# A change to a kernel

A Trainium2 kernel in Tile. Each change is traced through the code before it is run; then its result is given, and at the end why.

## The inputs

From the reference program:

~~~python
D_MODEL = 1024
BATCH = 1
SEQ = 1024
DEPTH = 2
GRID_W = 64
N_MIXERS = 2
NA_HEADS = 16
NA_HEAD_DIM = D_MODEL // NA_HEADS
NA_KH = 8
NA_KW = 16
DA_HEADS = 8
DA_HEAD_DIM = D_MODEL // (2 * DA_HEADS)
Q_BLOCK = 128
T5_BUCKETS = 32
T5_MAX_DIST = 128
D_FF = 2816
CONV_WIDTH = 3
PLE_DIM = 256
N_NORMS = 5
N_A_LAYERS = (DEPTH + 1) // 2
N_B_LAYERS = DEPTH // 2
EPS = 1e-6
kernel_name = "hybrid_natten_diffattn_convglu_encoder"
_drawn_inputs = setup_inputs
def setup_inputs(seed: int = 0) -> dict:
    key = jax.random.key(seed)
    ks = jax.random.split(key, 20)
    f32 = jnp.float32
    D, F = D_MODEL, D_FF
    nrm = lambda k, s: jax.random.normal(k, s, f32)
    return {
        'x': nrm(ks[0], (BATCH, SEQ, D)),
        'p': nrm(ks[1], (DEPTH, BATCH, SEQ, PLE_DIM)),
        'norm_g': 1.0 + 0.05 * nrm(ks[2], (DEPTH, N_NORMS, D)),
        'na_w_qkv': nrm(ks[3], (N_A_LAYERS, D, 3 * D)) * D ** -0.5,
        'na_rpb': 0.1 * nrm(ks[4], (N_A_LAYERS, NA_HEADS, 2 * NA_KH - 1, 2 * NA_KW - 1)),
        'na_w_o': nrm(ks[5], (N_A_LAYERS, D, D)) * D ** -0.5,
        'da_w_qkv': nrm(ks[6], (N_B_LAYERS, D, 3 * D)) * D ** -0.5,
        'da_lambda': 0.1 * nrm(ks[7], (N_B_LAYERS, 4, DA_HEAD_DIM)),
        'da_subln_g': 1.0 + 0.05 * nrm(ks[8], (N_B_LAYERS, 2 * DA_HEAD_DIM)),
        'da_w_o': nrm(ks[9], (N_B_LAYERS, D, D)) * D ** -0.5,
        't5_table': 0.1 * nrm(ks[10], (T5_BUCKETS, DA_HEADS)),
        'ffn_w_in': nrm(ks[11], (DEPTH, D, 2 * F)) * D ** -0.5,
        'ffn_conv_w': nrm(ks[12], (DEPTH, CONV_WIDTH, F)) * CONV_WIDTH ** -0.5,
        'ffn_conv_b': 0.02 * nrm(ks[13], (DEPTH, F)),
        'ffn_w_out': nrm(ks[14], (DEPTH, F, D)) * F ** -0.5,
        'ple_w_gate': nrm(ks[15], (DEPTH, D, D)) * D ** -0.5,
        'ple_w_proj': nrm(ks[16], (DEPTH, PLE_DIM, D)) * PLE_DIM ** -0.5,
    }
def setup_inputs(seed=0):
    import zlib
    import numpy as np
    out = dict(_drawn_inputs(seed))
    spreads = {}
    factors = {'t5_table': 3.679, 'ffn_conv_b': 3.834}
    for name, (base, spread) in spreads.items():
        noise = np.random.default_rng([zlib.crc32(name.encode()), seed]).standard_normal(out[name].shape)
        drawn = base * np.exp(spread * noise) if base else spread * noise
        out[name] = __import__('jax').numpy.asarray(drawn.astype(out[name].dtype))
    for name, factor in factors.items():
        out[name] = (out[name] * factor).astype(out[name].dtype)
    return out
~~~

## The kernel

This version passes the check below. Parts that the changes do not touch are left out, as marked.

~~~python
import math
from contextlib import ExitStack
import concourse.bass as bass
import concourse.tile as tile
from concourse import mybir
from concourse._compat import with_exitstack
F32 = mybir.dt.float32
F32R = mybir.dt.float32r
AF = mybir.ActivationFunctionType
ALU = mybir.AluOpType
PSUM = bass.MemoryType.PSUM
DRAM = bass.MemoryType.DRAM
ENG = mybir.EngineType
P = 128
D = 1024
SEQ = 1024
NT = SEQ // P
KT = D // P
# ... lines 19 to 21 left out
KEYS = 3 * P
# ... lines 23 to 29 left out
RPITCH = 31
CW = 31 * RPITCH
RW = 1440
FW = 2 * SEQ - 1
TW = FW - P + 1
BIG = 1e30
class Begun:
    def __init__(self, trunk, layer, X):
        self.trunk, self.layer, self.X = trunk, layer, X
        self.A = [trunk.weights_of(layer, 0)]
        self.o = [{k: trunk.operand(self.A[0][k]) for k in ("A11", "A12")}, {}]
        self.begun = []
    def weight(self, f, k):
        self.o[f][k] = self.trunk.operand(self.A[f][k])
    def weights(self):
        k = self.trunk
        k.spare = k.page(k.r1, "r1", (P, 8, 512))
        self.S = k.spare[:, :4].rearrange("p (f s) (k n) -> p f s k n", f=2, k=4)
        self.A.append(k.weights_of(self.layer, 1, k.spare[:, 6:].rearrange("p a (k n) -> p (a k) n", k=4)))
        self.weight(1, "A11")
    def one(self, f):
        k = self.trunk
        ps = k.bank(k.pj)
        k.product(ps, self.o[f]["A11"], self.X["B11"], True)
        self.begun.append([self.A[f], self.S[:, f], ps, k.spare[:, 4 + f], None, None])
    def copy(self, f):
        ps, p1 = self.begun[f][2:4]
        self.trunk.nc.scalar.activation(p1, ps, AF.Copy)
    def two(self, f):
        self.trunk.product(self.begun[f][2], self.o[f]["A12"], self.X["B21"], False)
    def sum1(self, f):
        A, S = self.A[f], self.S[:, f]
        self.trunk.nc.vector.tensor_tensor(out=S[:, 0], in0=A["A21"], in1=A["A22"], op=ALU.add)
    def sum2(self, f):
        A, S = self.A[f], self.S[:, f]
        self.trunk.nc.vector.tensor_tensor(out=S[:, 1], in0=S[:, 0], in1=A["A11"], op=ALU.subtract)
    def high(self, f, s):
        k = self.trunk
        o = k.page(k.ws, "ws", (P, 2, 4, P), F32R)
        k.high(self.S[:, f, s], o[:, 0])
        self.begun[f][5 - s] = o
# ... lines 71 to 76 stand in the diff
        self.i, self.out, self.taps = ins, out, taps or {}
        pool = lambda name, bufs, **k: ctx.enter_context(tc.tile_pool(name=name, bufs=bufs, reuse_waits="tile", **k))
        self.const = pool("const", 1)
        self.small = pool("small", 4)
        self.raw = pool("raw", 3)
        self.ws = pool("ws", 4)
        self.r1 = pool("r1", 4)
        self.r2 = pool("r2", 4)
        self.pj = pool("pj", 2, space=PSUM)
        self.tr = pool("tr", 2, space=PSUM)
        self.dram = pool("dram", 1, space=DRAM)
        self.n = 0
    def uid(self, s):
        self.n += 1
        return f"{s}_{self.n}"
    def page(self, pool, tag, shape=(P, D), dt=F32, **k):
        return pool.tile(list(shape), dt, tag=tag, name=self.uid(tag), **k)
    def col(self, tag):
        return self.small.tile([P, 1], F32, tag=tag, name=self.uid(tag))
    def bank(self, pool=None):
        return (pool or self.tr).tile([P, 512], F32, tag="b1", name=self.uid("b1"))
    def scratch(self, name, shape):
        if name in self.taps:
            return self.taps[name]
        return self.dram.tile(list(shape), F32, tag=name, name=name)
    def high(self, src, hi):
        return self.nc.scalar.activation(hi, src, AF.Copy).ins
    def low(self, src, hi, lo):
        return self.nc.vector.tensor_tensor(out=lo, in0=src, in1=hi.bitcast(F32), op=ALU.subtract).ins
    def split(self, src, hi, lo, scale=None):
        nc = self.nc
        if scale is None:
            return self.high(src, hi), self.low(src, hi, lo)
        nc.scalar.activation(hi, src, AF.Copy, scale=scale)
        nc.vector.scalar_tensor_tensor(
            out=lo, in0=src, scalar=scale, in1=hi.bitcast(F32), op0=ALU.mult, op1=ALU.subtract
        )
    def behind(self, later, first):
        why = mybir.DependencyInfo(mybir.DependencyClass.NoSync, mybir.DependencyReason.DATA)
        for a in later:
            for b in first:
                if a.engine == b.engine:
                    self.tc.add_manual_dep(a, b.name, why, reason="order")
    def load_split(self, src, shape=(P, D), dst=None, scale=None):
        raw = self.page(self.raw, "raw", shape)
        self.asked = self.nc.sync.dma_start(raw, src).ins
# ... lines 123 to 126 left out
        self.did = self.split(raw, hi, lo, scale)
        return hi, lo
    def mm3(self, out, sta, mov, first, last, onto=False):
        mm = self.nc.tensor.matmul
        mm(out, sta[0], mov[0], start=first, stop=False, skip_group_check=onto)
        mm(out, sta[0], mov[1], start=False, stop=False, skip_group_check=onto)
        mm(out, sta[1], mov[0], start=False, stop=last, skip_group_check=onto)
    def rstd(self, src, junk, tag="ss"):
        ss = self.col(tag)
        self.squared = self.nc.scalar.activation(junk, src, AF.Square, scale=D**-0.5, accum_out=ss).ins
        self.nc.vector.tensor_single_scalar(out=ss, in_=ss, scalar=EPS, op=ALU.add)
# ... lines 138 to 147 left out
    def transposed(self, h, put, pool=None, groups=(0, 1)):
        for g in groups:
            put(g, self.turned(h, g, pool))
# ... lines 151 to 201 left out
    def put_hT(self, hT, t, unblock=False):
        def put(g, ps):
            hi, lo = hT[0][g], hT[1][g]
            if unblock:
                v = lambda a: a.rearrange("p k (r c i) -> p k r c i", r=ROWS, c=NB)[:, :, :, t, :]
                self.split(ps.rearrange("p k (r i) -> p k r i", r=ROWS), v(hi), v(lo))
            else:
                self.split(ps, hi[:, :, t * P : t * P + P], lo[:, :, t * P : t * P + P])
# ... lines 210 to 212 left out
    def proj(self, w, hT, dst, tb, a=0, b=512):
        for kt in range(KT):
            self.mm3(
                dst[:, a:b], (w[0][:, kt, :], w[1][:, kt, :]), self.hT_of(hT, kt, slice(tb * 512 + a, tb * 512 + b)),
                kt == 0, kt == KT - 1,
            )
            yield
    def project(self, w, hT, dst, tb, a=0, b=512):
        for _ in self.proj(w, hT, dst, tb, a, b):
            pass
    def wblock(self, src):
        return self.load_split(src, (P, KT, P))
    def first_weights(self, layer):
        W = self.i["qkv"][layer]
        return self.wblock(W[KT]), self.wblock(W[0])
    def head_pages(self):
        A, B = (self.page(self.r2, "r2", (P, 4, SEQ), F32R) for _ in range(2))
        return [A[:, 0], A[:, 1]], [A[:, 2], A[:, 3]], [B[:, 0], B[:, 1]], B
    own = [slice(0, 64), slice(64, 128)]
    def put_keys(self, ps, s, KH, KL, maps=(0, 1)):
# ... lines 233 to 249 left out
    def qkv_stream(self, layer, hT, x, first, mid):
        nc = self.nc
        W = self.i["qkv"][layer]
        if layer == 0:
            begun, wv = first
        else:
            wk, wq = first
        values = lambda: None
        for j in range(KT):
            if layer == 1:
                A = self.page(self.r2, "r2", (P, 4, SEQ), F32R)
            else:
                Q, KH, KL, B = self.head_pages() if j else begun
# ... lines 263 to 273 left out
            def queries(tb):
                s = slice(tb * 512, tb * 512 + 512)
                ps = self.bank(self.pj)
                for kt, _ in enumerate(self.proj(wq, hT, ps, tb)):
                    if j == 0 and tb == 0:
                        mid(kt)
                    yield
                if layer == 1:
                    self.split(ps, A[:, 0, s], A[:, 1, s], -0.125)
                else:
                    self.put_queries(ps, s, Q)
            if j or layer:
                yield from keys(0)
                if j == 0:
                    yield from queries(0)
                yield from keys(1)
                wv = self.wblock(W[2 * KT + j])
                if j > 0:
                    yield from queries(0)
                yield from queries(1)
            self.qk[j] = (Q, KH, KL) if layer == 0 else A
            if j == KT - 1:
                emb = self.embeddings(layer)
                next(emb)
            if j + 1 < KT:
                wk = self.wblock(W[KT + j + 1])
                if layer == j == 0:
                    self.behind(self.did, self.entered)
            if layer == 0:
                v = B[:, 2:4].rearrange("p a (t m w) -> p (a t) m w", t=4, m=2)
                def put(g, t):
                    o, t = v[:, 4 * g : 4 * g + 4], t.rearrange("p k (m w) -> p k m w", m=2)
                    self.split(t, o[:, :, :, 0:64], o[:, :, :, 64:128])
            else:
                v = self.page(x, "v", (P, KT, P))
                def put(g, t):
                    nc.scalar.activation(v[:, 4 * g : 4 * g + 4], t, AF.Copy)
            vT = self.page(self.raw, "raw")
            tables = self.da_tables() if j == layer == 0 else None
            for tb in range(2):
                ps = self.bank(self.pj)
                for kt, _ in enumerate(self.proj(wv, hT, ps, tb)):
                    if tables and tb == 0 and kt > 3:
                        next(tables)
                    if tb == 1 and kt == (4, 7)[layer]:
                        self.transposed(vT, put, groups=(0,))
                        self.v[2 * j] = v
                    yield
                nc.scalar.activation(vT[:, tb * 512 : tb * 512 + 512], ps, AF.Copy)
            if j + 1 < KT:
                wq = self.wblock(W[j + 1])
            if layer == 0:
                if j == 0:
                    self.lam()
                self.da_skew(j)
            def values(j=j, v=v, vT=vT, put=put):
                self.transposed(vT, put, groups=(1,))
                self.v[2 * j + 1] = v
        yield
        values()
        self.last_rows(layer)
        yield from emb
# ... lines 336 to 356 stand in the diff
        f = R.rearrange("q w -> (q w)")
        dst = bass.AP(f.tensor, f.offset + 8 * RPITCH, [[CI * RW + RPITCH, ROWS], [RW + 1, CI], [1, 465]])
        nc.sync.dma_start(dst, self.i["na_rpb"][h].partition_broadcast(P))
        S = self.page(x, "shift", (P, 16, RPITCH), bufs=1)
        o = 15 * RPITCH + 7
        nc.sync.dma_start(S.rearrange("p a b -> p (a b)")[:, 0 : CW - o], R[:, o:CW])
        B = self.page(x, "bias", (P, 896))
        for a, nb, k0 in ((0, 3, 0), (384, 2, 8), (640, 2, 0)):
            v = lambda w: w[:, a : a + nb * P].rearrange("p (b r i) -> p b r i", b=nb, r=ROWS)
            s = S[:, :, k0 : k0 + nb * CI].rearrange("p r (b i) -> p b r i", b=nb)
            nc.gpsimd.tensor_tensor(out=v(B), in0=v(self.mask), in1=s, op=ALU.subtract)
        return B
    def softmax_pre(self, s, bias, e):
        nc = self.nc
        mn = self.col("mn")
        nc.vector.tensor_tensor_reduce(
            out=e, in0=s, in1=bias, scale=1.0, scalar=3e38, op0=ALU.add, op1=ALU.min, accum_out=mn
# ... lines 374 to 377 left out
    def na_scores(self, x, n):
# ... lines 379 to 381 left out
        Q, KH, KL = self.qk[j]
        if g == 0:
            self.bias = self.na_bias(x, 2 * j + m)
        E = self.page(x, "E", (P, 2, KEYS))
        first = []
        for u in range(2):
# ... lines 388 to 390 left out
            first.append(k0)
            ba = 384 if c == 0 else 640 if c == NB - 1 else 0
            s = self.ps.tile([P, 512], F32, tag="s", name=self.uid("s"))
            q, ks = Q[m][:, c * P : c * P + P], slice(k0 * P, k1 * P)
            mm(s[:, :nk], q, KH[m][:, ks], start=True, stop=False)
            mm(s[:, :nk], q, KL[m][:, ks], start=False, stop=True)
            e = E[:, u, :nk]
# ... lines 398 to 402 left out
        if g > 0:
            blocks.append((2 * g - 1, 0))
        if g < 3:
            blocks.append((2 * g + 2, 1))
        self.chunk[n] = E, first, blocks
    def na_turn(self, x, n, g):
        E, first, blocks = self.chunk[n]
        t = self.bank()
        part = blocks[4 * g : 4 * g + 4]
        for i, (kb, u) in enumerate(part):
            ka = (kb - first[u]) * P
            self.nc.tensor.transpose(t[:, i * P : i * P + P], E[:, u, ka : ka + P], self.ident)
        c = n % 4 * 2
        places = [3 * kb + c + u - kb + 1 for kb, u in part]
# ... lines 417 to 420 left out
    def na_values(self, x, n, oT):
# ... lines 422 to 434 left out
        for i, (kb, c, w) in enumerate(steps):
            out, at = o[:, c % 4 * P : (c % 4 + w) * P], 3 * kb + c - kb + 1
# ... lines 437 to 452 left out
    def na(self, hT, oT, first, mid):
        nc = self.nc
        N = 4 * N_HEADS
        with self.tc.tile_pool(name="xa0", bufs=2, reuse_waits="tile") as x, \
# ... lines 457 to 473 left out
            self.tick(3 / 6)
            for n in range(N + 2):
# ... lines 476 to 478 left out
                if n - 2 == N - 9:
                    self.jobs[:0] = self.after_values
                    self.after_values = []
                self.tick(0.3)
                if n + 1 < N:
                    self.need(self.qk, (n + 1) // 8)
                    self.na_scores(x, n + 1)
                self.tick(0.3)
                if n < N:
                    self.na_turn(x, n, 0)
                self.tick(0.2)
                if n < N:
                    self.na_turn(x, n, 1)
                self.tick(0.2)
            self.drain()
    def da_tables(self):
        nc = self.nc
        t = self.page(self.r2, "r2", (32, 2, 2048))
# ... lines 497 to 500 left out
        for c in range(4):
            s = slice(c * 512, min(c * 512 + 512, FW))
            ps = self.bank()[:D_HEADS, : s.stop - s.start]
            nc.tensor.matmul(ps, tab, hot[:, s], start=True, stop=True)
            nc.scalar.activation(f[:, s], ps, AF.Copy)
            if c < 3:
                yield
        self.t5 = self.dram.tile([D_HEADS, FW], F32, tag="t5f", name="t5f")
        nc.sync.dma_start(self.t5, f)
        self.skewed = []
        yield
    def da_skew(self, h):
        W = FW + P
        R = self.dram.tile([P, W], F32, tag=f"t5s{h}", name=f"t5s{h}")
        flat = R.rearrange("q w -> (q w)")
        dst = bass.AP(flat.tensor, flat.offset, [[W + 1, P], [1, FW]])
        copy = self.nc.sync.dma_start(dst, self.t5[h].partition_broadcast(P)).ins
        self.behind([copy], [self.asked])
        self.skewed.append(R)
    def da_scores(self, x, n):
        nc = self.nc
        h, t = n // NT, n % NT
        A = self.qk[h]
        if t == 0:
            self.T = self.page(x, "T", (P, TW))
            nc.sync.dma_start(self.T, self.skewed[h][:, P - 1 : P - 1 + TW])
        s = [self.ps.tile([P, 1024], F32, tag="s", name=self.uid("s")) for _ in range(2)]
        q = slice(t * P, t * P + P)
        for half in range(2):
            w = slice(half * 512, half * 512 + 512)
            for z, (a, b) in enumerate(((0, 2), (0, 3), (1, 2))):
                for m in range(2):
# ... lines 533 to 539 stand in the diff
        c = self.col("c")
        nc.vector.reciprocal(c, sm)
        nc.vector.scalar_tensor_tensor(out=c, in0=r0, scalar=c, in1=self.neglam, op0=ALU.mult, op1=ALU.mult)
        nc.vector.reciprocal(r0, r0)
        done = nc.vector.scalar_tensor_tensor(out=w, in0=e[1], scalar=c, in1=w, op0=ALU.mult, op1=ALU.add).ins
        self.job(self.exp, done)
    def da_turn(self, x, n, g):
        nc = self.nc
        w, r0 = self.chunk[n][:2]
        if g == 0:
            self.chunk[n] = w, r0, self.page(x, "wT", (P, KT, P))
        wT = self.chunk[n][2]
        t = self.bank()
        for k in range(4):
            c = (4 * g + k) * P
            nc.tensor.transpose(t[:, k * P : k * P + P], w[:, c : c + P], self.ident)
        t = t.rearrange("p (k t) -> p k t", k=4)
        if g == 0:
            self.turned_w = nc.scalar.activation(wT[:, 0:4], t, AF.Copy).ins
        else:
            self.job(self.turned_w, nc.vector.tensor_copy(wT[:, 4:8], t).ins)
    def da_values(self, x, n):
        nc = self.nc
        V = self.v[2 * (n // NT)]
        _, r0, wT = self.chunk[n]
        b = self.bank()
        o = b[:, :P]
        for k in range(KT):
            nc.tensor.matmul(o, wT[:, k], V[:, k], start=k == 0, stop=k == KT - 1)
# ... lines 569 to 571 left out
        nc.vector.tensor_scalar(out=r, in0=r, scalar1=1.0 / P, scalar2=EPS, op0=ALU.mult, op1=ALU.add)
# ... lines 573 to 575 left out
    def da_out(self, x, n, oT):
        nc = self.nc
        h, t = n // NT, n % NT
        b, os = self.chunk.pop(n)
        tr = b[:, P : 2 * P]
        nc.tensor.transpose(tr, os, self.ident)
        cols = slice(t * P, t * P + P)
        if h == D_HEADS - 1:
            if t == 0:
                self.opage = self.page(self.raw, "raw")
            nc.scalar.activation(self.opage[:, cols], tr, AF.Copy, scale=self.subg)
        else:
            ot = self.page(x, "ot", (P, P))
            nc.scalar.activation(ot, tr, AF.Copy, scale=self.subg)
            nc.sync.dma_start(oT[h][:, cols], ot)
    def da(self, hT, oT, first, mid):
        N = NT * D_HEADS
# ... lines 593 to 604 stand in the diff
                    self.need(self.v, (n - 1) // NT * 2 + 1)
                    self.da_values(x, n - 1)
                if n + 1 < N:
                    self.need(self.qk, (n + 1) // NT)
                    self.da_scores(x, n + 1)
                if n == N:
                    self.drain()
                if n < N:
                    self.da_turn(x, n, 0)
                self.tick(0.34)
                if n < N:
                    self.da_turn(x, n, 1)
                self.tick(0.16)
                if n > 0:
                    self.da_out(x, n - 1, oT)
                self.tick(0.5)
    def psum(self, name, bufs):
        return self.tc.tile_pool(name=self.uid("ps" + name), bufs=bufs, space=PSUM, reuse_waits="tile")
    def resident(self, pool, tag, src, scale):
        rows = []
        parts = [self.page(pool, tag, (P, 4, D), F32R) for _ in range(2)]
        for kt in range(KT):
            if kt == 2:
                yield
            if kt == 4:
                parts = [self.page(pool, tag, (P, 4, D), F32R) for _ in range(2)]
            raw = self.page(self.ws, "ws") if kt < 2 else self.page(self.raw, "raw")
            self.nc.sync.dma_start(raw, src[kt * P : kt * P + P])
            rows.append(tuple(a[:, kt % 4] for a in parts))
            self.split(raw, *rows[kt], scale[:, kt : kt + 1])
        yield rows
    def last_rows(self, layer):
        nc = self.nc
        src = self.i[("na_w_o", "da_w_o")[layer]]
        self.W, self.part0 = [], None
        page = lambda dt=F32R: self.page(self.r1, "r1", (P, 4, D), dt)
        pages = [page(), page(), page(F32)]
        raw = {}
        def load(kt):
            if kt < 4:
                raw[kt] = pages[2][:, kt]
            else:
                raw[kt] = self.page(self.raw, "raw")
            nc.sync.dma_start(raw[kt], src[kt * P : kt * P + P])
        def row(kt):
            if kt == 4:
                del pages[2]
                pages.extend([page(), page()])
            hi, lo = pages[2 * (kt // 4) : 2 * (kt // 4) + 2]
            parts = hi[:, kt % 4], lo[:, kt % 4]
            did = self.split(raw.pop(kt), *parts)
            self.W.append(parts)
            if kt == 4:
                raw["part"] = self.part_raw(layer, 0)
            if kt == 5:
                load(6)
            return did
        def part():
            self.part0 = self.part_of(raw.pop("part"))
            load(7)
            return self.did
        for kt in range(6):
            load(kt)
        self.jobs += [lambda kt=kt: row(kt) for kt in range(6)] + [part, None] + [lambda kt=kt: row(kt) for kt in (6, 7)]
        if layer == 1:
            def second():
# ... lines 671 to 677 stand in the diff
            if todo:
                self.behind(todo(), (act, dve))
    def hurry(self):
        todo = self.jobs.pop(0)
        if todo:
            todo()
    def row(self, kt):
        while len(self.W) <= kt:
            self.hurry()
        return self.W[kt]
    def times(self, out, sta, mov, first=True):
        for _ in self.times_steps(out, sta, mov, first):
            pass
    def times_steps(self, out, sta, mov, first=True, last=True):
        mm = self.nc.tensor.matmul
        n = len(sta)
        for k, ((sh, sl), (wh, wl)) in enumerate(zip(sta, mov)):
            for z, (a, b) in enumerate(((sh, wh), (sh, wl), (sl, wh))):
                for half in range(len(out)):
                    w = slice(half * 512, half * 512 + 512)
                    mm(out[half], a, b[:, w], start=first and k + z == 0, stop=last and k == n - 1 and z == 2)
                if z == 0:
                    yield
            yield
    def part_raw(self, layer, t):
        raw = self.page(self.raw, "raw", (P, KT - 1, P))
        self.nc.sync.dma_start(raw, self.oT[layer][: KT - 1, :, t * P : t * P + P].rearrange("j p t -> p j t"))
        return raw
    def part_of(self, raw):
        hi, lo = self.page(self.ws, "ws", (P, KT, P), F32R), self.page(self.ws, "ws", (P, KT, P), F32R)
        self.did = self.split(raw, hi[:, : KT - 1], lo[:, : KT - 1])
# ... lines 709 to 711 left out
    def first_out(self):
        while self.part0 is None:
            self.hurry()
        hi, lo = self.part0
        m = [self.bank(self.pj), self.bank(self.pj)]
        yield
        yield from self.times_steps(
            m, [(hi[:, k], lo[:, k]) for k in range(KT - 1)], (self.row(k) for k in range(KT - 1)), last=False
        )
        self.row(KT - 1)
        self.out0 = hi, lo, m
    def second_out(self):
        while self.part1 is None:
            self.hurry()
        hi, lo = self.part1
        m = self.ps.tile([P, D], F32, tag="s", name=self.uid("m"))
        m = [m[:, :512], m[:, 512:]]
        yield from self.times_steps(m, [(hi[:, k], lo[:, k]) for k in range(KT - 1)], self.W, last=False)
        self.out1 = hi, lo, m
    def mix_out(self, layer, x_in, x1):
        nc = self.nc
        sub = ALU.subtract
        X = {k: self.page(self.r2, "r2", (P, 2, 4, 512), F32R) for k in ("B11", "T2", "B21", "T1")}
        self.xl = self.tc.tile_pool(name=f"xl{layer}", bufs=1, reuse_waits="tile", side="right")
        xl = self.xl.__enter__()
        with ExitStack() as pools:
            x = pools.enter_context(self.tc.tile_pool(name=f"xb{layer}", bufs=2, reuse_waits="tile"))
# ... lines 739 to 742 left out
            W, last = self.W, self.opage
# ... lines 744 to 749 left out
            def load(t, xi=None, part=None):
                hi, lo = part or self.out_part(layer, t)
                self.split(last[:, t * P : t * P + P], hi[:, KT - 1], lo[:, KT - 1])
                return hi, lo, xi or load_x(t)
            with self.tc.manual_schedule(engines={ENG.SP}):
                second = self.out_part(layer, order[1]) if layer == 0 else self.out1[:2]
# ... lines 756 to 760 left out
            def of(a, t):
                if layer == 0:
                    return a.rearrange("p k (r c i) -> p k r c i", r=ROWS, c=NB // 2)[:, :, :, t % 4, :]
                return a[:, :, t % 4 * P : t % 4 * P + P]
# ... lines 765 to 767 left out
            tt = nc.vector.tensor_tensor
            def grid(a):
                return a.rearrange("p k (r i) -> p k r i", r=ROWS) if layer == 0 else a
            def sums(h):
                return [grid(h[:, w : w + 512].rearrange("p (k t) -> p k t", k=4)) for w in (0, 512)]
# ... lines 773 to 781 left out
            def put(t, h):
                t1, t2 = sums(h)
                def of_group(g, ps):
                    if t < 4:
                        self.split(grid(ps), *both(("B11", "B21")[g], t))
                        if g == 1:
                            self.high(grid(ps), of(b21, t))
                    elif g == 0:
                        sum_t1(t, ps, t1)
                        self.high(grid(ps), of(b12, t))
                        self.split(t1, *both("T1", t))
                    else:
                        self.high(grid(ps), of(b22, t))
                        sum_t2(t, t1, t2)
                        self.split(t2, *both("T2", t))
                        sum_t3(t), sum_t4(t, t2)
                return of_group
            def product_of(n, t, amid=None):
                hi, lo, xi = ready.pop(0)
                part = [(hi[:, k], lo[:, k]) for k in range(KT)]
# ... lines 802 to 903 left out
    def weights_of(self, layer, f, second=None):
        raw = []
# ... lines 906 to 910 left out
    def operand(self, src, pool=None):
        o = self.page(self.ws, "ws", (P, 2, 4, P), F32R) if pool is None else self.page(pool, "wa", (P, 2, 4, P), F32R, bufs=4)
        self.did = self.split(src, o[:, 0], o[:, 1])
        return o
# ... lines 915 to 919 left out
    def gated(self, layer, X, spill, spare):
        nc = self.nc
        sub, add = ALU.subtract, ALU.add
        cw = lambda k, f: self.convw[:, layer, k, f : f + 1]
        S, Z = self.spare[:, :4].rearrange("p s (k n) -> p s k n", k=4), self.spare[:, 4:]
# ... lines 925 to 951 left out
        with self.tc.tile_pool(name=f"xd{layer}", bufs=1, reuse_waits="tile") as y, self.psum("c", 2) as pc:
            tt, act, pool = nc.vector.tensor_tensor, nc.scalar.activation, nc.gpsimd.tensor_tensor
# ... lines 954 to 958 left out
            class Block:
                def __init__(b, f, begun=None):
                    b.f, b.begun = f, begun is not None
                    if b.begun:
                        b.A, b.T, b.pa, b.p1, s2, s1 = begun
                        b.o = {"S2": s2, "S1": s1}
                    else:
                        b.A, b.T, b.o = self.weights_of(layer, f), S, {}
                    b.v, b.c = vs[f % 2], cvs[f % 3]
                def at(b, s):
                    n = int(s[1]) - 1
                    return b.T[:, n % 2 if b.begun else n]
                def sum(b, s, tt=tt):
# ... lines 972 to 974 left out
                    of = lambda k: b.A[k] if k in b.A else b.at(k)
                    tt(out=b.at(s), in0=of(x), in1=of(y), op=op)
                def part(b, *keys):
                    for k in keys:
                        own = b.begun or k not in ("A11", "A12", "S3")
                        b.o[k] = self.operand(b.A[k] if k in b.A else b.at(k), y if own else None)
# ... lines 981 to 1090 left out
            for f in range(FT):
# ... lines 1092 to 1116 left out
                p, c, t1, t2 = f // 2, b.c, slice(0, 512), slice(512, 1024)
# ... lines 1118 to 1127 left out
    def mixed(self, layer, f_acc, spill, spare, ps):
        nc = self.nc
        sub, add = ALU.subtract, ALU.add
# ... lines 1131 to 1137 left out
        self.turns = 0
        def quadrant(n, q):
            c = min(2, NP - 2 * n)
            if (n, q) not in loaded:
                loaded.add((n, q))
                src = w[:, 2 * n : 2 * n + c, q // 2, q % 2 * 512 : q % 2 * 512 + 512]
# ... lines 1144 to 1147 left out
        def product(ps, key, mov, first, read=()):
            for n in range((NP + 1) // 2):
                c = min(2, NP - 2 * n)
                raw = self.page(self.raw, "raw", (P, 2, 512))
                asked.append(nc.sync.dma_start(raw[:, :c], spill[key][2 * n : 2 * n + c].rearrange("n p t -> p n t")).ins)
                b = mov(n)
                for i in range(c):
                    at = self.turns % 4
# ... lines 1156 to 1176 left out
        c11, c12 = [f_acc[t][:, :512] for t in range(4)], [f_acc[t][:, 512:] for t in range(4)]
# ... lines 1178 to 1180 left out
        def sums(out, ps, b):
            return [nc.vector.tensor_tensor(out=out[t], in0=ps[t], in1=b[t], op=add).ins for t in range(4)]
# ... lines 1183 to 1200 left out
    def embed(self, layer, f_acc, x, x1, x3, product, ps):
        nc = self.nc
        last = layer == 1
        next(product)
        hT = None if last else self.hT_pages(self.r1, "r1")
# ... lines 1206 to 1208 left out
        h, part, e, opened = [None] * NT, [None] * NT, [None] * NT, []
# ... lines 1210 to 1220 left out
        def turn(t, pool=None):
            hi, lo = part[t] = [self.page(self.ws, "ws", (P, KT, P), F32R) for _ in range(2)]
            self.transposed(h[t], lambda g, ps: self.split(ps, hi[:, 4 * g : 4 * g + 4], lo[:, 4 * g : 4 * g + 4]), pool)
# ... lines 1224 to 1235 left out
        def to_next(t, groups=(0, 1)):
            self.transposed(e[t], self.put_hT(hT, t), self.pj if t < NT - 2 else None, groups)
        def mid(k):
# ... lines 1239 to 1243 left out
        for n, _ in enumerate(product):
# ... lines 1245 to 1249 left out
        W = next(gates)
# ... lines 1251 to 1274 left out
    def embeddings(self, layer):
        nc = self.nc
        a = self.page(self.r2, "r2", (P, 2, 2, SEQ), F32R)
        b = self.page(self.r2, "r2", (P, 2, 2, D), F32R)
        load = []
        for o, src in ((a, self.i["pT"]), (b, self.i["ple_w_proj"])):
            for k in range(2):
                load.append((src[layer][k * P : k * P + P], (o[:, k, 0], o[:, k, 1])))
        raws, done = [], []
        def begin(pool, tag):
            raws.append(self.page(pool, tag))
            nc.sync.dma_start(raws[-1], load[len(raws) - 1][0])
        def job(n):
            did = self.split(raws[n], *load[n][1])
            if len(raws) < len(load):
                begin(self.raw, "raw")
            done.append(n)
            return did
        for p, t in ((self.raw, "raw"), (self.ws, "ws"), (self.ws, "ws"))[: 3 if layer == 0 else 1]:
            begin(p, t)
        todo = [lambda n=n: job(n) for n in range(4)]
        self.jobs += todo[: 2 if layer == 0 else 4]
        self.after_values = [] if layer else todo[2:]
        yield
        assert not self.after_values
        while len(done) < len(load):
            self.hurry()
        for t in range(NT):
            s = slice(t * P, t * P + P)
            e = self.page(self.ws, "ws")
            for half in range(2):
                w = slice(half * 512, half * 512 + 512)
                o = self.bank(self.pj)
                for k in range(2):
                    self.mm3(o, (a[:, k, 0, s], a[:, k, 1, s]), (b[:, k, 0, w], b[:, k, 1, w]), k == 0, k == 1)
                    yield
                nc.scalar.activation(e[:, w], o, AF.Copy)
            nc.sync.dma_start(self.pp[layer][s], e)
    def enter(self, hT):
        hs = [self.page(self.r2, "r2", (P, 4, D)) for _ in range(2)]
        first = Q, KH, KL, _ = self.head_pages()
        W = self.i["qkv"][0]
        nc = self.nc
        with self.tc.tile_pool(name="xe", bufs=1, reuse_waits="tile") as x, \
             self.tc.manual_schedule(engines={ENG.SP, ENG.Activation, ENG.DVE}):
            def load(t):
                xs.append(self.page(x, "x", bufs=NT))
                self.nc.sync.dma_start(xs[t], self.rows_of(self.i["x"], t, True))
            def block(src):
                raw = self.page(self.raw, "raw", (P, KT, P))
# ... lines 1325 to 1341 left out
            def turn(t):
                self.transposed(hs[t // 4][:, t % 4], self.put_hT(hT, t))
# ... lines 1344 to 1355 left out
            def put(n):
                s = slice(n * 512, n * 512 + 512)
                return (lambda m: self.put_keys(banks[0], s, KH, KL, (m,))), (lambda: self.put_queries(banks[1], s, Q))
            xs, sums, banks = [], [], [None, None]
            row, ones, g0 = self.page(x, "row", (1, D)), self.page(x, "ones", (1, P)), self.page(x, "g0")
# ... lines 1361 to 1365 left out
            wk = block(W[KT])
            load(2), load(3)
            wq = block(W[0])
            for t in range(4, NT):
                load(t)
            wv = block(W[2 * KT])
# ... lines 1372 to 1376 left out
            wk = parts(wk)
# ... lines 1378 to 1381 left out
            wq = parts(wq)
# ... lines 1383 to 1408 left out
            wv = parts(wv)
# ... lines 1410 to 1413 left out
    def run(self):
# ... lines 1415 to 1421 left out
        hT = self.hT_pages(self.r1, "r1")
        self.constants()
        first, mid = self.enter(hT)
        self.late_constants()
        for n in range(2):
            if n == 1:
                first = self.first_weights(1)
            (self.na, self.da)[n](hT, self.oT[n], first, mid)
            X = self.mix_out(n, x_in[n], x1[n])
# ... lines 1431 to 1433 left out
            with self.tc.tile_pool(name=f"xc{n}", bufs=1, reuse_waits="tile") as x, \
                 self.tc.tile_pool(name=f"xe{n}", bufs=1, reuse_waits="tile") as y:
# ... lines 1436 to 1440 left out
                hT, mid = next(begun)
@with_exitstack
def trunk_kernel(ctx, tc, ins, out, taps=None):
    trunk = Trunk(ctx, tc, ins, out, taps)
    with tc.manual_schedule(engines={mybir.EngineType.PE}):
        trunk.run()
def lay_out(x, p, norm_g, na_w_qkv, na_rpb, na_w_o, da_w_qkv, da_lambda, da_subln_g, da_w_o, t5_table,
# ... lines 1448 to 1456 left out
    mid = row_ok & (kc >= ci) & (kc < ci + 16)
# ... lines 1458 to 1484 left out
def kernel(**inputs):
# ... lines 1486 to 1490 left out
    ins = {n[3:]: nc.dram_tensor(n, a.shape, mybir.dt.from_np(a.dtype), kind="ExternalInput").ap() for n, a in arrays.items()}
# ... lines 1492 to 1496 left out
~~~

## The check

Each version is built for the chip and then run in the instruction-level simulator with its race detector on. The run must end, and the outputs must be finite and agree with the reference within bounds. A version can fail by a data race, a semaphore race, a deadlock, NaN or inf, wrong values, a read of memory that it has not written, or a refusal by the build. The simulator fills memory that was never written with NaN and refuses most reads of bytes that still belong to an earlier tile. Tile gives a tile its slot at its first write; tiles of one tag take their slots in the order in which the code first writes them, while other ready work may be reordered; a deadlock over slots is found when the kernel is built. The race detector takes semaphore waits and drains, with what follows from them, as order. Queue order serves between TensorE's matmuls and transposes, except in the row-tile case below; on another engine it does not order a compute instruction's write after an earlier compute instruction's read, whatever the distance. It also counts as data races, when nothing orders them, two engines on one PSUM bank and 32-partition quadrant, reads included; two matmuls from different row tiles of one tiling mode into one bank and quadrant; and two Pool instructions in which different Q7 cores both read or both write the same 16 partitions, the cores being counted from each operand's start partition. A wait on an engine's compute instruction covers its earlier compute instructions. Most reads of SBUF or PSUM bytes last written under another tensor's name are refused, padding included.

## Change 1, to the kernel above

~~~diff
--- before.py
+++ after.py
@@ -71,6 +71,78 @@
         return o
     def low(self, f, s, o):
         self.trunk.low(self.S[:, f, s], o[:, 0], o[:, 1])
+PAIRS = [("kq", 1), ("kq", 2), ("v", 2), ("kq", 3), ("kq", 4), ("v", 4), ("kq", 5), ("kq", 6), ("v", 6), ("kq", 7)]
+PRODUCTS = (
+    ("A11", "B11", 0), ("S2", "T2", 1), ("A12", "B21", 0), ("S3", "T3", 1), ("S1", "T1", 2), ("A22", "T4", 1), ("S4", "B22", 2),
+)
+class Pair:
+    def __init__(self, trunk, W, room, kind, j):
+        self.trunk, self.room, self.kind, self.j = trunk, room, kind, j
+        self.src = (W[KT + j], W[j]) if kind == "kq" else (W[2 * KT + j], W[2 * KT + j + 1])
+        self.A, self.o, self.ps = {}, {}, {}
+    def load(self, n):
+        k = self.trunk
+        w = k.page(k.raw, "raw", (P, KT, P))
+        k.nc.sync.dma_start(w, self.src[n])
+        self.A[f"A{n + 1}1"], self.A[f"A{n + 1}2"] = w[:, :4], w[:, 4:]
+    def sums(self):
+        A, tt = self.A, self.trunk.nc.gpsimd.tensor_tensor
+        S = lambda n: self.room[:, n].rearrange("p (k n) -> p k n", k=4)
+        A["S1"], A["S2"], A["S3"], A["S4"] = (S(n) for n in range(4))
+        tt(out=A["S1"], in0=A["A21"], in1=A["A22"], op=ALU.add)
+        tt(out=A["S2"], in0=A["S1"], in1=A["A11"], op=ALU.subtract)
+        tt(out=A["S3"], in0=A["A11"], in1=A["A21"], op=ALU.subtract)
+        tt(out=A["S4"], in0=A["A12"], in1=A["S2"], op=ALU.subtract)
+    def operand(self, q):
+        k = PRODUCTS[q][0]
+        self.o[k] = self.trunk.operand(self.A[k])
+    def begin(self, x):
+        k = self.trunk
+        if self.kind == "kq":
+            self.h = k.page(k.r2, "r2", (P, 4, SEQ), F32R)
+        else:
+            self.h = [k.page(x, "v", (P, KT, P), bufs=3) for _ in range(2)]
+    def bank(self, n, q):
+        first = n not in self.ps
+        if first:
+            self.ps[n] = self.trunk.bank(self.trunk.pj)
+        return self.ps[n], first
+    def out(self, row, half, src, turns, turn, wait):
+        k, j = self.trunk, self.j
+        if self.kind == "v":
+            turns.append([wait, turn(self.h[row], half, src, 2 * (j + row) + half)])
+            return
+        s = slice(half * 512, half * 512 + 512)
+        if row:
+            k.split(src, self.h[:, 0, s], self.h[:, 1, s], -0.125)
+        else:
+            k.split(src, self.h[:, 2, s], self.h[:, 3, s])
+    def put(self, q, turns, turn):
+        nc, ps = self.trunk.nc, self.ps
+        tt, act = nc.vector.tensor_tensor, nc.scalar.activation
+        c11, p1, u, w, c5 = (self.room[:, n] for n in (1, 4, 5, 6, 7))
+        if q == 0:
+            act(p1, ps[0], AF.Copy)
+        elif q == 1:
+            tt(out=u, in0=ps[1], in1=p1, op=ALU.add)
+        elif q == 2:
+            if self.kind == "v":
+                act(c11, ps[0], AF.Copy)
+            self.out(0, 0, c11 if self.kind == "v" else ps[0], turns, turn, 3)
+        elif q == 3:
+            tt(out=w, in0=ps[1], in1=p1, op=ALU.add)
+        elif q == 4:
+            act(c5, ps[2], AF.Copy)
+            nc.gpsimd.tensor_tensor(out=w, in0=w, in1=c5, op=ALU.add)
+            self.out(1, 1, w, turns, turn, 4)
+        elif q == 5:
+            tt(out=p1, in0=ps[1], in1=p1, op=ALU.add)
+            self.out(1, 0, p1, turns, turn, 3)
+        else:
+            tt(out=u, in0=ps[2], in1=u, op=ALU.add)
+            self.out(0, 1, u, turns, turn, 3)
+            if self.kind == "kq":
+                self.trunk.qk[self.j] = self.h
 class Trunk:
     def __init__(self, ctx, tc, ins, out, taps=None):
         self.ctx, self.tc, self.nc = ctx, tc, tc.nc
@@ -336,21 +408,146 @@
         yield from self.first_out()
         if layer == 1:
             yield from self.second_out()
+    def da_stream(self, hT, x, first, mid):
+        nc = self.nc
+        W = self.i["qkv"][1]
+        wk, wq = first
+        turns = []
+        def step():
+            for t in turns:
+                t[0] -= 1
+            while turns and turns[0][0] < 0:
+                turns.pop(0)[1]()
+        A = self.page(self.r2, "r2", (P, 4, SEQ), F32R)
+        def plain(w, tb, wait=None):
+            s = slice(tb * 512, tb * 512 + 512)
+            ps = self.bank(self.pj)
+            for kt, _ in enumerate(self.proj(w, hT, ps, tb)):
+                if wait:
+                    wait(kt)
+                step()
+                yield
+            return s, ps
+        s, ps = yield from plain(wk, 0)
+        self.split(ps, A[:, 2, s], A[:, 3, s])
+        s, ps = yield from plain(wq, 0, mid)
+        self.split(ps, A[:, 0, s], A[:, 1, s], -0.125)
+        s, ps = yield from plain(wk, 1)
+        self.split(ps, A[:, 2, s], A[:, 3, s])
+        wv = self.wblock(W[2 * KT])
+        s, ps = yield from plain(wq, 1)
+        self.split(ps, A[:, 0, s], A[:, 1, s], -0.125)
+        self.qk[0] = A
+        tt, pool = nc.vector.tensor_tensor, nc.gpsimd.tensor_tensor
+        sub, add = ALU.subtract, ALU.add
+        part = lambda k, t: tuple(h[k][:, :, t * 512 : t * 512 + 512] for h in hT)
+        B11, B12, B21, B22 = part(0, 0), part(0, 1), part(1, 0), part(1, 1)
+        ring = self.page(self.r2, "r2", (P, 4, 2, 512), F32R)
+        raw = ring.bitcast(F32)
+        room = self.page(self.r2, "r2", (P, 8, 512))
+        stash = {n: self.dram.tile([4, P, 2, 512], F32, tag=f"stash{n}", name=f"stash{n}") for n in ("T2", "T3", "T4")}
+        f = lambda a: a.bitcast(F32)
+        def sums(k):
+            b = [tuple(f(a)[:, k] for a in x) for x in (B11, B12, B21, B22)]
+            t1, t2, t3, t4 = room[:, k], room[:, 4 + 3 * (k % 2)], room[:, 5], room[:, 6]
+            pool(out=t1, in0=b[1][0], in1=b[0][0], op=sub)
+            pool(out=t1, in0=t1, in1=b[1][1], op=add)
+            pool(out=t1, in0=t1, in1=b[0][1], op=sub)
+            tt(out=t2, in0=b[3][0], in1=t1, op=sub)
+            tt(out=t2, in0=t2, in1=b[3][1], op=add)
+            pool(out=t3, in0=t2, in1=b[0][0], op=sub)
+            pool(out=t3, in0=t3, in1=b[0][1], op=sub)
+            tt(out=t4, in0=b[2][0], in1=t2, op=sub)
+            tt(out=t4, in0=t4, in1=b[2][1], op=add)
+            for n, (key, t) in enumerate((("T2", t2), ("T3", t3), ("T4", t4))):
+                at = (3 * k + n) % 4
+                self.split(t, ring[:, at, 0], ring[:, at, 1])
+                nc.sync.dma_start(stash[key][k], raw[:, at])
+        def turn(v, g, src, way):
+            def of():
+                self.transposed(src, lambda _, t: nc.scalar.activation(v[:, 4 * g : 4 * g + 4], t, AF.Copy), groups=(0,))
+                self.v[way] = v
+            return of
+        tiles = []
+        for j in range(2):
+            v = self.page(x, "v", (P, KT, P), bufs=3)
+            vT = self.page(self.raw, "raw")
+            for tb in (0, 1) if j == 0 else (1, 0):
+                def also(kt):
+                    if kt % 4 == 1 and len(tiles) < 4:
+                        sums(len(tiles))
+                        tiles.append(kt)
+                s, ps = yield from plain(wv, tb, also)
+                nc.scalar.activation(vT[:, s], ps, AF.Copy)
+                turns.append([5, turn(v, tb, vT[:, s], 2 * j + tb)])
+                if j == tb == 1:
+                    for k in range(4):
+                        self.split(room[:, k], B12[0][:, k], B12[1][:, k])
+                    pairs = [Pair(self, W, room, *a) for a in PAIRS]
+                    pairs[0].load(0), pairs[0].load(1)
+                    pairs[0].sums()
+            if j == 0:
+                wv = self.wblock(W[2 * KT + 1])
+        moving = {"B11": B11, "B21": B21, "T1": B12, "B22": B22}
+        loads = [k for _ in pairs for k in ("T2", "T3", "T4")]
+        def load(k):
+            if todo[k] < len(loads):
+                nc.sync.dma_start(raw[:, k], stash[loads[todo[k]]][k])
+                todo[k] += 1
+        todo = [0] * 4
+        for k in range(4):
+            load(k)
+        emb = None
+        for n in range(3):
+            pairs[0].operand(n)
+        for i, p in enumerate(pairs):
+            last = i == len(pairs) - 1
+            after = None if last else pairs[i + 1]
+            p.begin(x)
+            for q, (a, b, bank) in enumerate(PRODUCTS):
+                if q + 3 < 7:
+                    p.operand(q + 3)
+                elif after:
+                    after.operand(q - 4)
+                if after and q in (1, 2):
+                    after.load(q - 1)
+                if after and q == 4:
+                    after.sums()
+                if last and q == 6:
+                    emb = self.embeddings(1)
+                    next(emb)
+                ps, first = p.bank(bank, q)
+                for k in range(4):
+                    mov = (ring[:, k, 0], ring[:, k, 1]) if b in stash else tuple(o[:, k] for o in moving[b])
+                    o = p.o[a]
+                    self.mm3(ps, (o[:, 0, k], o[:, 1, k]), mov, first and k == 0, k == 3, not first)
+                    if b in stash:
+                        load(k)
+                    step()
+                    yield
+                p.put(q, turns, turn)
+        yield
+        while turns:
+            turns.pop(0)[1]()
+        self.last_rows(1)
+        yield from emb
+        yield from self.first_out()
+        yield from self.second_out()
     def begin(self, stream):
-        self.stream, self.qk, self.v, self.credit = stream, {}, {}, 0.0
+        self.stream, self.qk, self.v, self.credit, self.rate = stream, {}, {}, 0.0, 6
         self.jobs = []
     def tick(self, part):
-        self.credit += part * 48 / 8
+        self.credit += part * self.rate
         while self.credit >= 1:
             self.credit -= 1
             if self.stream is not None:
                 self.stream = None if next(self.stream, self) is self else self.stream
     def need(self, made, j):
         while j not in made:
-            self.tick(8 / 48)
+            self.tick(1 / self.rate)
     def drain(self):
         while self.stream is not None:
-            self.tick(8 / 48)
+            self.tick(1 / self.rate)
     def na_bias(self, x, h):
         nc = self.nc
         R = self.skew[h % 2]
@@ -533,7 +730,7 @@
                     o = slice(64 * m, 64 * m + 64)
                     nc.tensor.matmul(s[m][:, w], A[o, a, q], A[o, b, w], start=z == 0, stop=z == 2)
         a = (NT - 1 - t) * P
-        e = [self.page(x, f"E{m}") for m in range(2)]
+        e = [self.page(x, f"E{m}", bufs=2 - m) for m in range(2)]
         r0, sm = [self.softmax_pre(s[m], self.T[:, a : a + SEQ], e[m]) for m in range(2)]
         w = e[0]
         self.chunk[n] = w, r0
@@ -593,12 +790,13 @@
         self.spool = self.psum("s", 2)
         self.ps = self.spool.__enter__()
         with self.tc.tile_pool(name="xa1", bufs=2, reuse_waits="tile") as x:
-            self.begin(self.qkv_stream(1, hT, x, first, mid))
+            self.begin(self.da_stream(hT, x, first, mid))
             self.chunk = {}
             self.need(self.qk, 0)
             self.da_scores(x, 0)
             self.tick(12 / 6)
             for n in range(N + 1):
+                self.rate = 6.5 if n < 2 * NT else 5.14
                 if n == N:
                     self.tick(0.6)
                 if n > 0:
@@ -671,7 +869,7 @@
                 self.part1 = self.out_part(layer, SECOND)
                 return self.did
             self.part1 = None
-            self.jobs += [None, second]
+            self.jobs += [None] * 4 + [second]
     def job(self, act, dve):
         if self.jobs:
             todo = self.jobs.pop(0)
~~~

### Trace

1. Hunks in order.
- `PAIRS`, `PRODUCTS` and `Pair` are new. They use tags "raw", "ws", "r2", "v", PSUM pool `pj` and the `room` page.
- `da_stream` replaces `qkv_stream` for layer 1. It adds `ring` and `room` (both "r2"), DRAM `stashT2/T3/T4`, and rewrites the B12 part of `hT`.
- `begin`, `tick`, `need` and `drain` use `self.rate`.
- `E1` goes to one buffer, while "v" goes to three.
- The rate is 6.5 while `n < 16`, then 5.14.
- `[None] * 4` precedes `second`.

2. Algebra. `sums(k)` gives t1 = B12-B11, t2 = B22-t1, t3 = t2-B11 = B22-B12, t4 = B21-t2. Weights: S1 = A21+A22, S2 = S1-A11, S3 = A11-A21, S4 = A12-S2. Bank 0 holds A11·B11, then + A12·B21 = C11. Bank 1 holds S2·T2, then + S3·T3, then + A22·T4. Bank 2 holds S1·T1, then + S4·B22. With p1 the first product: u = U2, w = U3, w + c5 = C22, bank 1 + p1 = C21, bank 2 + u = C12. All four agree with the Winograd form, the sign of T4 included. For "kq", row 0 is `W[KT + j]` into pages 2 and 3, and row 1 is the query at -0.125 into pages 0 and 1, as `da_scores` reads them.

3. Is the accumulation sound across reads? `first and k == 0` gives start only on a bank's first product. Later ones run with start False over columns whose bits are set, so they add. The Trainium skill (PSUM) says that hardware allows a synchronised read in the middle of a group, and here each product ends with stop at `k == 3` before it is read. No other start goes to that bank, since transposes use `tr`. With `pj` at 2, ps[2] takes the slot of ps[0], last read in `put(2)`, written before q = 4. The next pair's ps[0] takes the slot of ps[1], last read in `put(5)`. ACT and DVE reads of one bank are ordered by Tile.

4. Is B12 overwritten too early? `also` runs `sums` at kt 1 and 5, so the four sums finish within j = 0. The j = 1 order is tb 1, then tb 0. The splits into B12 come after tb 1, and the remaining plain block reads only tokens 0 to 511. T1 sits in `room[:, 0..3]` while t2, t3 and t4 use 4/7, 5 and 6. `pairs[0].sums()` rewrites rooms 0 to 3 after those splits. Closed by `for tb in (0, 1) if j == 0 else (1, 0)`.

5. Room reuse between pairs. At q = 3 operand 6 (S4) is made, and at q = 4 `after.sums()` writes rooms 0 to 3. For "v", c11 is room 1 and is pushed with wait 3 after q = 2. Four steps in q = 3 take it to -1, so its transpose is written before those sums. w is pushed at 4 and fires at q6 k0. p1 fires at q6 k3, and u at the next pair's q0 k3, before the next writes of rooms 4 and 5. No stale source appears.

6. Ring and stash. Tile k stores three pieces at `(3 * k + n) % 4`, and twelve stores fill the stashes. Then `load(k)` preloads T2. After each stash product on piece k, the next key is loaded: T3, T4, T2 and so on, 30 keys, matching q = 1, 3, 5. The last trips stop on `todo[k] < len(loads)`. Both sides of the DMA are F32 through the bitcast, so no cast is asked of HWDGE, which the Trainium skill (DMA) says cannot cast. The bytes were already rounded when split. Whether the builder objects to an F32R operand whose bytes a DMA wrote is not settled by the printed lines.

7. Raw and ws slots. Raw has 3. Pair i holds two, and the next loads come at q = 1 and 2. src[0] is free after operand 2 and the sums, while src[1] is free after operand 5, written at q = 2 before `after.load(1)`. For pair 0 the third slot is vT of j = 1, whose last turn fires at pair step 6, in q = 1, before `load(1)`. ws has 4: operands q to q+3. These fit exactly.

8. Can r2 lock up? ring and room leave two head pages. A page's first write comes at `put(2)`, which must be written after the scores that free the older head, or the in-order PE stalls. Stream calls: `need(qk, 0)` takes 33, then 12, giving 45. At n = 1, `need(v, 1)` draws on to call 54. Then C(n) = 48 + 6.5n up to C(16) = 152, then +5.14 each. Pair i's `put(2)` is call 64 + 28i + 13.
- Head 2: call 105; scores(7) at C(6) = 87.
- Head 3: 161; scores(15) at C(14) = 139.
- Head 4: 189; scores(23) at C(22) = 182.8. Iteration 23 starts near 188, so it is one iteration late enough.
- Head 5: 245 against C(30) = 224.
- Head 6: 273 against C(38) = 265.
- Head 7: 329 against C(46) = 306.
Every case is the right way round.

9. v pages, three slots. v3 is written at call 145, v0 being freed at n = 8 (C = 100). v5 is written at 229, v2 freed at n = 24 (193). v7 is written at 313, v4 freed at n = 40 (275). Row 1 sets `v[2h+1]` before `v[2h]`: could `need` accept half a head? For head 3, v[7] comes at call 145 and v[6] at 148, needed at n = 25. Head 1's halves are both present near call 70, needed at n = 9. Not reachable early.

10. The tail. `embeddings(1)` starts at call 341, in iteration 52. Its `a` takes the ring slot, unread after q = 5. `last_rows` comes at call 346, at the end of iteration 53, after `put(6)` at 345. The last two embedding jobs are hurried there, with `b` in the room slot. Rows 4 and 5 fall in iteration 56, so `part_raw` for tile 0 follows `da_out(48)`. Embedding pages in ws end at call 378, C(60) = 378. With the extra Nones `second` falls in iteration 61, after the last `e`, so part0 and part1 do not starve it. `second_out` first writes its score bank at call 393, within iteration 62, and scores(63) is written earlier in that iteration.

11. Engine legality and space. Pool operands are all SBUF, F32, starting at partition 0, so every core keeps its own partitions, and GpSimd touches no PSUM. One fewer `E1` (4 KiB) pays for one more `v` (4 KiB). With one `E1`, its last reader is inside the same `da_scores`. The stashes are DRAM.

12. Weighing. No fault is found. The tightest places are head 4's page, closed by 189 against 182.8, and `second`, closed by the four Nones. The riskiest new access is the matmul on `ring` after a DMA reload, ordered by Tile's tracking of that same tile through `load(k)`. The residue is the unseen builder check on F32R bytes and slot order under reordering. A pass is forecast.

Verdict before the run: it passes the check (chance of passing: 75 in 100).

### Result

The version passed the check.

## Why change 1 passed

A near version deadlocked:

~~~text
DeadlockException: Deadlock detected!
Tile r1_2883_17811 (needed by I-17814, InstDMACopy from kernel.py::1106) is waiting for a slot of tag 'r1' of pool 'r1' (bufs=4); all of that tag's slots are held by r1_2601_16302, r1_2602_16303, r1_2661_16547, r1_2662_16548.
Tile ws_2729_16828 (needed by I-16850, InstActivation from kernel.py::1509) is waiting for a slot of tag 'ws' of pool 'ws' (bufs=4); all of that tag's slots are held by ws_2686_16643, ws_2687_16644, ws_2733_16841, ws_2734_16842.
[cut]
~~~

From that version to this one:

~~~diff
--- before.py
+++ after.py
@@ -870,5 +870,5 @@
                 return self.did
             self.part1 = None
-            self.jobs += [None, second]
+            self.jobs += [None] * 4 + [second]
     def job(self, act, dve):
         if self.jobs:
~~~

The tightest place is tag "ws", with four slots. `part0` and `part1` take two each, and each `e` page of `embeddings(1)` needs one.

`last_rows` fills `jobs` at stream call 346, late in iteration 53, and two jobs run per iteration. With `[None] * 4`, `second` runs at `da_scores(62)` in iteration 61. The last `e` is finished at call 378, at the end of iteration 59. `second_out` starts only at call 393, so `part1` is ready in time.

In the near version, `[None, second]` puts `second` at `da_turn(59, 1)`, after call 374. The last `e` was created at call 374, but its first `activation` comes at call 376. The message fits: `ws_2729_16828` waits at I-16850, while `ws_2733_16841` and `ws_2734_16842` were made in between and hold slots beside `ws_2686_16643` and `ws_2687_16644`. These pairs are likely `part1` and `part0`. Their last readers come later in the manually ordered PE stream, behind matmuls that wait for `e` to drain its bank. The r1 line is likely downstream.

The deciding rule, that a slot is given at first write, comes from the check's description. The message shows the full tag.

The trace in hindsight. The forecast was right. Step 10 decided it: it placed `second` in iteration 61, "after the last `e`", so that both parts "do not starve it"; the near version's message confirms that risk. The recount agrees: embeddings at call 341, `last_rows` at 346, last `e` at 378 against C(60) = 378.16, `second_out` at 393 before C(63) = 393.6. Step 8's margin for head 4, 189 against 182.8, also holds. The result settles step 6's doubt for `ring`, whose reloads come by DMA from the DRAM stashes, for the builder and simulator only; on a chip it is not run. Step 12's doubt about slot order under reordering is settled for this build. The bodies of `out_part` and the rest of `mix_out` are left out.

To carry over. When a change shifts the pace of a stream that shares a tag with queued jobs, count the call at which each page is first written, not created, and check that pages held for a later consumer cannot fill the tag before the last short-lived page is written.
